# Retention output norm: the inverse root moved to GpSimd, with a new constant tile and a new semaphore

A Trainium2 kernel in raw Bass, reviewed for correctness before it was run.

## The reference

~~~python
import jax, jax.numpy as jnp
from jax import lax
import numpy as np
D_MODEL = 1024
BATCH = 1
SEQ = 512
DEPTH = 2
DEC_BATCH = 1
DEC_SEQ = 32
PAST_LEN = 512
CHUNK = 64
Q_BLOCK = 128
D_FF = 2816
N_SUB = 3
MLA_HEADS = 8
MLA_NOPE = 64
MLA_ROPE = 32
MLA_V = 64
Q_RANK = 256
KV_RANK = 128
MLA_IN = Q_RANK + KV_RANK + MLA_ROPE
RET_HEADS = 8
RET_DK = 64
RET_DV = 64
RET_IN = 2 * RET_HEADS * RET_DK + 2 * RET_HEADS * RET_DV
D_IN = MLA_IN + RET_IN
D_MIX = MLA_HEADS * MLA_V + RET_HEADS * RET_DV
ROPE_BASE = 10000.0
EPS = 1e-6
MLA_SCALE = (MLA_NOPE + MLA_ROPE) ** -0.5
RET_SCALE = RET_DK ** -0.5
NEG_INF = -1e30
kernel_name = "hybrid_mla_retention_streaming_step"
def rms_norm(x, g=None):
    xf = x.astype(jnp.float32)
    y = xf * lax.rsqrt(jnp.mean(jnp.square(xf), axis=-1, keepdims=True) + EPS)
    if g is not None:
        y = y * g.astype(jnp.float32)
    return y.astype(x.dtype)
def rope(x, pos):
    half = x.shape[-1] // 2
    inv = ROPE_BASE ** (-jnp.arange(half, dtype=jnp.float32) / half)
    ang = pos.astype(jnp.float32)[:, None] * inv[None, :]
    cos = jnp.cos(ang)[:, None, :]
    sin = jnp.sin(ang)[:, None, :]
    xf = x.astype(jnp.float32)
    x1, x2 = xf[..., :half], xf[..., half:]
    return jnp.concatenate([x1 * cos - x2 * sin, x2 * cos + x1 * sin], axis=-1).astype(x.dtype)
def swiglu(h, w1, w3, w2):
    return (jax.nn.silu(h @ w1) * (h @ w3)) @ w2
def modulated_pre(x, g, mods, j):
    return rms_norm(x, g) * (1.0 + mods[:, 3 * j + 1, None]) + mods[:, 3 * j, None]
def gated_post(x, o, g, mods, j, coef):
    return x + coef * mods[:, 3 * j + 2, None] * rms_norm(o, g)
def mla_project(z, pos, q_norm_g, kv_norm_g, w_uq, w_uk):
    b, s, _ = z.shape
    q_lat = rms_norm(z[..., :Q_RANK], q_norm_g)
    kv_lat = rms_norm(z[..., Q_RANK:Q_RANK + KV_RANK], kv_norm_g)
    k_pe = rope(z[..., Q_RANK + KV_RANK:MLA_IN][:, :, None, :], pos)[:, :, 0, :]
    q = (q_lat @ w_uq).reshape(b, s, MLA_HEADS, MLA_NOPE + MLA_ROPE)
    q_pe = rope(q[..., MLA_NOPE:], pos)
    q_abs = jnp.einsum('bshn,rhn->bshr', q[..., :MLA_NOPE],
                       w_uk.reshape(KV_RANK, MLA_HEADS, MLA_NOPE))
    return q_abs, q_pe, kv_lat, k_pe
def mla_attend(q_abs, q_pe, kv_lat, k_pe, q_pos, k_pos):
    s = jnp.einsum('bqhr,bkr->bhqk', q_abs, kv_lat) + jnp.einsum('bqhd,bkd->bhqk', q_pe, k_pe)
    s = s.astype(jnp.float32) * MLA_SCALE
    allowed = (k_pos[None, :] // CHUNK) <= (q_pos[:, None] // CHUNK)
    p = jax.nn.softmax(jnp.where(allowed, s, NEG_INF), axis=-1).astype(kv_lat.dtype)
    return jnp.einsum('bhqk,bkr->bqhr', p, kv_lat)
def mla_output(o_lat, w_uv):
    b, s = o_lat.shape[:2]
    o = jnp.einsum('bshr,rhv->bshv', o_lat, w_uv.reshape(KV_RANK, MLA_HEADS, MLA_V))
    return o.reshape(b, s, MLA_HEADS * MLA_V)
def ret_project(z, pos):
    b, s, _ = z.shape
    hk, hv = RET_HEADS * RET_DK, RET_HEADS * RET_DV
    q = rope(z[..., :hk].reshape(b, s, RET_HEADS, RET_DK), pos)
    k = rope(z[..., hk:2 * hk].reshape(b, s, RET_HEADS, RET_DK), pos) * RET_SCALE
    v = z[..., 2 * hk:2 * hk + hv].reshape(b, s, RET_HEADS, RET_DV)
    g = z[..., 2 * hk + hv:]
    return q, k, v, g
def retention_block(state, q, k, v):
    t = q.shape[1]
    log_g = jnp.log1p(-jnp.exp2(-5.0 - jnp.arange(RET_HEADS, dtype=jnp.float32)))
    n = jnp.arange(t, dtype=jnp.float32)
    diff = n[:, None] - n[None, :]
    decay = jnp.where(diff >= 0.0, jnp.exp(jnp.maximum(diff, 0.0)[None] * log_g[:, None, None]), 0.0)
    qf, kf, vf = q.astype(jnp.float32), k.astype(jnp.float32), v.astype(jnp.float32)
    scores = jnp.einsum('bnhd,bmhd->bhnm', qf, kf) * decay[None]
    o = jnp.einsum('bhnm,bmhv->bnhv', scores, vf)
    cross = jnp.exp((n + 1.0)[:, None] * log_g[None, :])
    o = o + jnp.einsum('bnhd,bhdv->bnhv', qf, state) * cross[None, :, :, None]
    k_dec = kf * jnp.exp((t - 1.0 - n)[:, None] * log_g[None, :])[None, :, :, None]
    new_state = jnp.exp(t * log_g)[None, :, None, None] * state + jnp.einsum('bmhd,bmhv->bhdv', k_dec, vf)
    return new_state, o
def ret_output(o, g):
    b, s = o.shape[:2]
    return rms_norm(o).reshape(b, s, RET_HEADS * RET_DV).astype(g.dtype) * jax.nn.silu(g)
def setup_inputs(seed: int = 0) -> dict:
    key = jax.random.key(seed)
    ks = jax.random.split(key, 24)
    f32 = jnp.float32
    nrm = lambda k, shape, scale: jax.random.normal(k, shape, f32) * scale
    return {
        'x_prompt': nrm(ks[0], (BATCH, SEQ, D_MODEL), 1.0),
        'x_sample': nrm(ks[1], (DEC_BATCH, DEC_SEQ, D_MODEL), 1.0),
        'cache_kv_latent': nrm(ks[2], (DEPTH, DEC_BATCH, PAST_LEN, KV_RANK), 1.0),
        'cache_k_rope': nrm(ks[3], (DEPTH, DEC_BATCH, PAST_LEN, MLA_ROPE), 1.0),
        'state_ret': nrm(ks[4], (DEPTH, DEC_BATCH, RET_HEADS, RET_DK, RET_DV), 0.5),
        'c_prompt': nrm(ks[5], (BATCH, D_MODEL), 1.0),
        'c_sample': nrm(ks[6], (DEC_BATCH, D_MODEL), 1.0),
        'ada_w': nrm(ks[7], (DEPTH, D_MODEL, 3 * N_SUB * D_MODEL), 0.3 * D_MODEL ** -0.5),
        'ada_b': nrm(ks[8], (DEPTH, 3 * N_SUB * D_MODEL), 0.02),
        'norm_pre': 1.0 + nrm(ks[9], (DEPTH, N_SUB, D_MODEL), 0.05),
        'norm_post': 1.0 + nrm(ks[10], (DEPTH, N_SUB, D_MODEL), 0.05),
        'ffn_w1': nrm(ks[11], (DEPTH, 2, D_MODEL, D_FF), D_MODEL ** -0.5),
        'ffn_w3': nrm(ks[12], (DEPTH, 2, D_MODEL, D_FF), D_MODEL ** -0.5),
        'ffn_w2': nrm(ks[13], (DEPTH, 2, D_FF, D_MODEL), D_FF ** -0.5),
        'w_in': nrm(ks[14], (DEPTH, D_MODEL, D_IN), D_MODEL ** -0.5),
        'q_norm': 1.0 + nrm(ks[15], (DEPTH, Q_RANK), 0.05),
        'kv_norm': 1.0 + nrm(ks[16], (DEPTH, KV_RANK), 0.05),
        'w_uq': nrm(ks[17], (DEPTH, Q_RANK, MLA_HEADS * (MLA_NOPE + MLA_ROPE)), Q_RANK ** -0.5),
        'w_uk': nrm(ks[18], (DEPTH, KV_RANK, MLA_HEADS * MLA_NOPE), KV_RANK ** -0.5),
        'w_uv': nrm(ks[19], (DEPTH, KV_RANK, MLA_HEADS * MLA_V), KV_RANK ** -0.5),
        'w_out': nrm(ks[20], (DEPTH, D_MIX, D_MODEL), D_MIX ** -0.5),
    }
def reference(x_prompt, x_sample, cache_kv_latent, cache_k_rope, state_ret, c_prompt, c_sample,
              ada_w, ada_b, norm_pre, norm_post, ffn_w1, ffn_w3, ffn_w2,
              w_in, q_norm, kv_norm, w_uq, w_uk, w_uv, w_out):
    def mixer_prompt(h, l):
        b, s, _ = h.shape
        pos = jnp.arange(s, dtype=jnp.int32)
        z = h @ w_in[l]
        q_abs, q_pe, kv_lat, k_pe = mla_project(z[..., :MLA_IN], pos, q_norm[l], kv_norm[l], w_uq[l], w_uk[l])
        nb = s // Q_BLOCK
        qa = q_abs.reshape(b, nb, Q_BLOCK, MLA_HEADS, KV_RANK).swapaxes(0, 1)
        qp = q_pe.reshape(b, nb, Q_BLOCK, MLA_HEADS, MLA_ROPE).swapaxes(0, 1)
        qpos = pos.reshape(nb, Q_BLOCK)
        o_lat = lax.map(lambda a: mla_attend(a[0], a[1], kv_lat, k_pe, a[2], pos), (qa, qp, qpos))
        o_lat = o_lat.swapaxes(0, 1).reshape(b, s, MLA_HEADS, KV_RANK)
        o_mla = mla_output(o_lat, w_uv[l])
        q, k, v, g = ret_project(z[..., MLA_IN:], pos)
        nc = s // CHUNK
        to_blocks = lambda t: t.reshape(b, nc, CHUNK, *t.shape[2:]).swapaxes(0, 1)
        r0 = jnp.zeros((b, RET_HEADS, RET_DK, RET_DV), jnp.float32)
        r_fin, o_ret = lax.scan(lambda r, xs: retention_block(r, xs[0], xs[1], xs[2]), r0,
                                (to_blocks(q), to_blocks(k), to_blocks(v)))
        o_ret = ret_output(o_ret.swapaxes(0, 1).reshape(b, s, RET_HEADS, RET_DV), g)
        out = jnp.concatenate([o_mla, o_ret], axis=-1) @ w_out[l]
        return out, (kv_lat, k_pe, r_fin.astype(h.dtype))
    def mixer_sample(h, l):
        t = h.shape[1]
        pos = PAST_LEN + jnp.arange(t, dtype=jnp.int32)
        z = h @ w_in[l]
        q_abs, q_pe, kv_lat, k_pe = mla_project(z[..., :MLA_IN], pos, q_norm[l], kv_norm[l], w_uq[l], w_uk[l])
        kv_all = jnp.concatenate([cache_kv_latent[l].astype(kv_lat.dtype), kv_lat], axis=1)
        kpe_all = jnp.concatenate([cache_k_rope[l].astype(k_pe.dtype), k_pe], axis=1)
        k_pos = jnp.arange(PAST_LEN + t, dtype=jnp.int32)
        o_mla = mla_output(mla_attend(q_abs, q_pe, kv_all, kpe_all, pos, k_pos), w_uv[l])
        q, k, v, g = ret_project(z[..., MLA_IN:], pos)
        r_new, o_ret = retention_block(state_ret[l].astype(jnp.float32), q, k, v)
        o_ret = ret_output(o_ret, g)
        out = jnp.concatenate([o_mla, o_ret], axis=-1) @ w_out[l]
        return out, (kv_lat, k_pe, r_new.astype(h.dtype))
    def layer(x, c, l, mixer):
        mods = (jax.nn.silu(c) @ ada_w[l] + ada_b[l]).reshape(c.shape[0], 3 * N_SUB, D_MODEL)
        h = modulated_pre(x, norm_pre[l, 0], mods, 0)
        x = gated_post(x, swiglu(h, ffn_w1[l, 0], ffn_w3[l, 0], ffn_w2[l, 0]), norm_post[l, 0], mods, 0, 0.5)
        h = modulated_pre(x, norm_pre[l, 1], mods, 1)
        o, st = mixer(h, l)
        x = gated_post(x, o, norm_post[l, 1], mods, 1, 1.0)
        h = modulated_pre(x, norm_pre[l, 2], mods, 2)
        x = gated_post(x, swiglu(h, ffn_w1[l, 1], ffn_w3[l, 1], ffn_w2[l, 1]), norm_post[l, 2], mods, 2, 0.5)
        return x, st
    y_prompt, y_sample = x_prompt, x_sample
    lat_p, kpe_p, ret_p, lat_s, kpe_s, ret_s = [], [], [], [], [], []
    for l in range(DEPTH):
        y_prompt, (a, b_, r) = layer(y_prompt, c_prompt, l, mixer_prompt)
        lat_p.append(a); kpe_p.append(b_); ret_p.append(r)
        y_sample, (a, b_, r) = layer(y_sample, c_sample, l, mixer_sample)
        lat_s.append(a); kpe_s.append(b_); ret_s.append(r)
    new_kv_latent_prompt = jnp.stack(lat_p)
    new_k_rope_prompt = jnp.stack(kpe_p)
    new_state_ret_prompt = jnp.stack(ret_p)
    new_kv_latent_sample = jnp.stack(lat_s)
    new_k_rope_sample = jnp.stack(kpe_s)
    new_state_ret_sample = jnp.stack(ret_s)
    return (y_prompt, y_sample, new_kv_latent_prompt, new_k_rope_prompt, new_state_ret_prompt,
            new_kv_latent_sample, new_k_rope_sample, new_state_ret_sample)
_drawn_inputs = setup_inputs
def setup_inputs(seed=0):
    import zlib
    import numpy as np
    out = dict(_drawn_inputs(seed))
    spreads = {}
    factors = {'cache_k_rope': 3.931, 'norm_post': 3.379, 'q_norm': 8.0}
    for name, (base, spread) in spreads.items():
        noise = np.random.default_rng([zlib.crc32(name.encode()), seed]).standard_normal(out[name].shape)
        drawn = base * np.exp(spread * noise) if base else spread * noise
        out[name] = __import__('jax').numpy.asarray(drawn.astype(out[name].dtype))
    for name, factor in factors.items():
        out[name] = (out[name] * factor).astype(out[name].dtype)
    return out
~~~

## The kernel before

This version passed the check below.

Parts that the change does not touch are left out, as marked.

~~~python
from contextlib import ExitStack
import numpy as np
import concourse.bass as bass
from concourse import mybir
F32 = mybir.dt.float32
F32R = mybir.dt.float32r
BF16 = mybir.dt.bfloat16
ALU = mybir.AluOpType
ACT = mybir.ActivationFunctionType
AX = mybir.AxisListType
P = 128
D = 1024
DEPTH = 2
NP_, NS = 512, 32
T = NP_ + NS
HT = T // 2
TW = T + 4
HW = TW // 2
PAST = 512
D_FF = 2816
KD = D // P
FT = D_FF // P
HEADS = 8
NOPE, ROPE, VD = 64, 32, 64
Q_RANK, KV_RANK = 256, 128
RDK = 64
EPS = 1e-6
MLA_SCALE = float((NOPE + ROPE) ** -0.5)
RET_SCALE = float(RDK ** -0.5)
NEG = -1e30
DN_T = FT // 2
UP_C = 2 * FT
DN_C = 2 * KD
Z_EARLY = 5
Z_C = Z_EARLY + 16
UQ_C = 2
MIX_C = Z_C + UQ_C + 1 + KD
OUT_C0 = Z_C + UQ_C + 1
CH = UP_C + DN_C + MIX_C + UP_C + DN_C
FFN_C = (0, UP_C + DN_C + MIX_C)
MIX_C0 = UP_C + DN_C
assert CH % 2 == 0 and UP_C % 4 == 0 and DN_C % 4 == 0 and MIX_C % 4 == 0
MODS = 9 * KD
ADA_RING = 4
ADA_A = 48
ADA_B = 24
COL_A = 2 * ADA_A // ADA_RING + 8
COL_B = 2 * ADA_B // ADA_RING + 4
N_CONST = 9
TRI = 10 * P
TRI_AT = [P * j * (j + 1) // 2 for j in range(4)]
ST_AT = [0, 512, 896, 1152]
# ... lines 53 to 57 left out
def streaming_trunk(nc, a, o):
    ctx = ExitStack()
    with ctx:
        def sb(name, shape, dt=F32):
            return ctx.enter_context(nc.sbuf_tensor(name, shape, dt))
        def overlay(alternatives):
            made, size = {}, 0
            for group in alternatives:
                with ExitStack() as scope:
                    total = 0
                    for item in group:
                        if isinstance(item, list):
                            inner, more = overlay(item)
                            room = "room_" + next(iter(inner))
                            scope.enter_context(nc.sbuf_tensor(room, [P, more // 4], F32))
                            made.update(inner)
                            total += more
                        else:
                            name, shape, dt = item
                            made[name] = scope.enter_context(nc.sbuf_tensor(name, shape, dt))
# ... lines 78 to 80 left out
        def signal(name, per_layer, before=0):
            return Signal(ctx.enter_context(nc.semaphore(name)), per_layer, before)
# ... lines 83 to 91 left out
        wide_rinv = sb("wide_rinv", [P, TW])
        rinv = wide_rinv[:, 0:T]
        squares = sb("squares", [P, T])
        ones = sb("ones", [P, P])
        mods = sb("mods", [P, 2, MODS])
        mul_pre = sb("mul_pre", [P, 3, 2, KD])
        mul_post = sb("mul_post", [P, 3, 2, KD])
        row_max, neg_max, exp_sum, inv_sum = (sb(n, [P, 8]) for n in ("row_max", "neg_max", "exp_sum", "inv_sum"))
        acc = sb("acc", [P, 2, ADA_RING])
        gains = sb("gains", [P, 3])
        junk = [tmp_v[:, v, :].bitcast(BF16)[:, 0:D] for v in range(2)]
        ident = sb("ident", [P, P])
        own_keys = [tmp_s[:, 0, :], tmp_s[:, 1, :], tmp_v[:, 0, :], tmp_v[:, 1, :]]
        half_ones = sb("half_ones", [P, P])
        k_decay = sb("k_decay", [P, 4, 4, 2])
        k_decays = sb("k_decays", [NS, HEADS])
        cross = sb("cross", [P, 4, 2, NS])
        own_head = sb("own_head", [P, 4, NS])
        state_decay = sb("state_decay", [P, 4])
        ada_b = sb("ada_b", [P, DEPTH * MODS + 16])
        g_pre = sb("g_pre", [P, DEPTH * 3 * KD + KD])
        g_post = sb("g_post", [P, DEPTH * 3 * KD])
        g_lat = sb("g_lat", [P, DEPTH * 3])
        eps = sb("eps", [P, 1])
        neg_row = sb("neg_row", [P, 64])
        scratch = sb("scratch", [P, 24])
        hm, size = overlay([
            [("h_hi", [P, KD, TW], F32R), ("h_lo", [P, KD, TW], F32R)],
            [("ada_w", [P, ADA_RING, D], F32), ("ada_end", [P, KD * TW - ADA_RING * D], F32),
             ("o_ffn", [P, KD, T], F32)],
            [("decay", [P, HEADS, 512], F32), ("q_cross", [P, 4, 2, NS], F32), ("ret_ss", [NS, HEADS, NS], F32),
             ("k_toks", [NS, 4, P], F32), ("k_tok", [P, 4, P], F32), ("ret_st0", [P, 2, TRI], F32)],
            [("ret_root", [P, 4, T], F32)],
            [("mla_hi", [P, 4, T], F32R), ("mla_lo", [P, 4, T], F32R),
             ("ret_hi", [P, 4, T], F32R), ("ret_lo", [P, 4, T], F32R)],
        ])
        sb("h_space", [P, size // 4])
        h_hi, h_lo, o_ffn, ada_w = hm["h_hi"], hm["h_lo"], hm["o_ffn"], hm["ada_w"]
        decay, mla_hi, mla_lo, ret_hi, ret_lo = hm["decay"], hm["mla_hi"], hm["mla_lo"], hm["ret_hi"], hm["ret_lo"]
        um, size = overlay([
            [("u_hi", [P, FT, T], F32R), ("u_lo", [P, FT, T], F32R)],
            [("kv", [P, T], F32), ("kpe", [P, T], F32), ("q_nope", [P, 4, T], F32), ("q_pe", [P, 2, T], F32),
             ("ret_v", [P, 4, T], F32), ("ret_g", [P, 4, T], F32), ("kv_tok", [P, 5, P], F32),
             ("w_ukv", [P, 8, P], F32), ("state_in", [P, 4, VD], F32), ("state_p", [P, 4, VD], F32),
             [[("ret_q", [P, 4, T], F32), ("ret_k", [P, 4, T], F32), ("z_tmp", [P, 2, TW], F32),
               [[("kpe_swap", [P, T], F32), ("q_pe_swap", [P, 2, T], F32), ("rope_tab", [P, 4, T], F32)],
# ... lines 138 to 147 left out
        u_hi, u_lo, kv, kpe, q_nope, q_pe = (um[n] for n in ("u_hi", "u_lo", "kv", "kpe", "q_nope", "q_pe"))
        ret_v, ret_g, kv_tok, w_ukv, ret_q, ret_k = (
            um[n] for n in ("ret_v", "ret_g", "kv_tok", "w_ukv", "ret_q", "ret_k"))
        kpe_swap, q_pe_swap, rope_tab, v_tok, state_in, zq = (
            um[n] for n in ("kpe_swap", "q_pe_swap", "rope_tab", "v_tok", "state_in", "zq"))
        qn_hi, qn_lo, state_p, k_tok = um["qn_hi"], um["qn_lo"], um["state_p"], hm["k_tok"]
        ret_st = [hm["ret_st0"], um["ret_st1"]]
        z_tmp = um["z_tmp"]
        ret_root, q_cross, ret_ss, k_toks = hm["ret_root"], hm["q_cross"], hm["ret_ss"], hm["k_toks"]
        q_abs, q_abss, q_pes, pt, prob, o_lat = (um[n] for n in ("q_abs", "q_abss", "q_pes", "pt", "prob", "o_lat"))
        o_lats, cache_kv, cache_pe, cache_tok, o_mix = (
            um[n] for n in ("o_lats", "cache_kv", "cache_pe", "cache_tok", "o_mix"))
        ps = ctx.enter_context(nc.psum_tensor("ps", [P, 8, 512], F32))
        def pair(b):
            return ps[:, b:b + 2, 0:HT]
        def wide_pair(b):
            return ps[:, b:b + 2, 0:HW]
        def halves(t):
            return t.rearrange("p (t n) -> p t n", t=2)
        out_inv = pair(4)
        def c_psum(v):
            return ps[:, 4 + 2 * v:6 + 2 * v, :].rearrange("p b n -> p (b n)")
# ... lines 170 to 178 left out
        x_new = [signal(f"x_new{i}", 12, 4) for i in range(2)]
        x_sq = signal("x_sq", 24)
        sums = signal("sums", 3 * KD + 3, 2)
        sq_added = signal("sq_added", 3 * (KD - 1), 2)
        rooted = signal("rooted", 6)
        inverted = signal("inverted", 6)
        h_high = signal("h_high", 54)
        h_ready = signal("h_ready", 54)
        H_AT = (0, 18, 36)
        up_out = signal("up_out", 4 * FT, 4)
        up_silu = signal("up_silu", 4 * FT)
        up_mul = signal("up_mul", 4 * FT, 4)
        up_hi = signal("up_hi", 2 * FT)
        up_lo = signal("up_lo", 2 * FT, 2)
        out_ev = signal("out_ev", 24)
        out_sq = signal("out_sq", 24)
        z_mul = signal("z_mul", Z_C)
        z_ev = signal("z_ev", Z_C)
        m_sq = signal("m_sq", 7)
        m_sum = signal("m_sum", 7)
        m_root = signal("m_root", 6)
        m_inv = signal("m_inv", 6)
        q_scaled = signal("q_scaled", 2)
        q_high = signal("q_high", 2)
        q_low = signal("q_low", 2)
        kv_ready = signal("kv_ready", 1)
        tables = signal("tables", 16 * 2)
        decay_in = signal("decay_in", 16)
        caches = signal("caches", 16 * 3)
        rope = signal("rope", 57)
        uq_mm = signal("uq_mm", 6)
        gains_in = signal("gains_in", 1)
        uq_ev = signal("uq_ev", 8)
        ukv_in = signal("ukv_in", 1)
        tok_mm = signal("tok_mm", 7)
        tok_ev = signal("tok_ev", 7)
        kt_mm = signal("kt_mm", 5)
        kt_ev = signal("kt_ev", 5)
        rs_mm = signal("rs_mm", 16)
        rs_mul = signal("rs_mul", 16)
        ro_mm = signal("ro_mm", 4)
        ro_ev = signal("ro_ev", 4)
        ss_mm = signal("ss_mm", 1)
# ... lines 222 to 225 left out
        st_ev = signal("st_ev", 4 * 4)
        ret_prod = signal("ret_prod", 8)
        ret_high = signal("ret_high", 4)
        ret_low = signal("ret_low", 4)
        qa_mm = signal("qa_mm", HEADS)
        qa_ev = signal("qa_ev", HEADS)
        SU = 4 * HEADS + 2
# ... lines 233 to 250 left out
        c_act = signal("c_act", 0)
        filled = signal("filled", 0)
        y_out = signal("y_out", 0)
        ITEMS = [("p", 0), ("p", 1), ("p", 2), ("p", 3), ("s", 0), ("p", 4), ("p", 5), ("s", 1), ("p", 6), ("p", 7)]
        FIRST_UNIT = []
# ... lines 256 to 327 left out
                        sp.dma_start(o["kpe"][bass.ds(l, 1)].rearrange("a p n -> p (a n)"), kpe[0:ROPE, :]).then_inc(stored.sem, 16)
                        sp.wait_ge(st_ev.sem, st_ev.at(l, 16))
                        sp.dma_start(o["state_p"][bass.ds(l, 1)].rearrange("a p i v -> p (a i) v"), state_p[:, :, :])\
                            .then_inc(stored.sem, 16)
                        sp.dma_start(o["state_s"][bass.ds(l, 1)].rearrange("a p i v -> p (a i) v"), state_in[:, :, :])\
                            .then_inc(stored.sem, 16)
                        sp.wait_ge(ro_mm.sem, ro_mm.at(l, 4))
                        sp.dma_start(cache_kv[:, 0:PAST], a["cache_kv"][bass.ds(l, 1)].rearrange("a p n -> p (a n)"))\
                            .then_inc(caches.sem, 16)
                        sp.dma_start(cache_pe[:, 0:PAST], a["cache_pe"][bass.ds(l, 1)].rearrange("a p n -> p (a n)"))\
                            .then_inc(caches.sem, 16)
                        sp.dma_start(cache_tok[:, :, :], a["cache_tok"][bass.ds(l, 1)].rearrange("a p b r -> p (a b) r"))\
                            .then_inc(caches.sem, 16)
                ffn(l, 1)
            for new in x_new:
                sp.wait_ge(new.sem, new.at(DEPTH, 0))
            sp.dma_start(o["y"], x[:, :, :]).then_inc(y_out.sem, 16)
            sp.wait_ge(y_out.sem, 16)
            sp.wait_ge(stored.sem, stored.at(DEPTH, 0))
        @block.gpsimd
        def _(pool):
            for k in range(2):
                pool.memset(scratch[:, k:k + 1], 0.0).then_inc(lo_done.sem, 1)
                pool.memset(scratch[:, 14 + k:15 + k], 0.0).then_inc(sq_added.sem, 1)
            def low(l, c, slot, width):
                pool.wait_ge(hi_done.sem, hi_done.at(l, c + 1))
                pool.tensor_tensor(w_lo[:, slot, 0:width], raw[:, slot, 0:width], w_hi[:, slot, 0:width].bitcast(F32),
                                   ALU.subtract).then_inc(lo_done.sem, 1)
            def add_square(l, j, m, buf):
                pool.wait_ge(out_sq.sem, out_sq.at(l, j * KD + m + 1))
                pool.wait_ge(sq_added.sem, sq_added.at(l, j * (KD - 1) + m))
                pool.tensor_tensor(squares[:, :], squares[:, :], tmp_s[:, buf, :], ALU.add).then_inc(sq_added.sem, 1)
            def add_first_squares(l, j):
                pool.wait_ge(out_sq.sem, out_sq.at(l, j * KD + 2))
                pool.tensor_tensor(squares[:, :], tmp_s[:, 0, :], tmp_s[:, 1, :], ALU.add).then_inc(sq_added.sem, 2)
            def add_odd(l, j, m):
                pool.wait_ge(x_prod.sem, x_prod.at(l, j * KD + m + 1))
                pool.tensor_tensor(x[:, m, :], x[:, m, :], tmp_v[:, 1, :], ALU.add).then_inc(x_new[1].sem, 1)
            def turn_over(l, j, chunk):
                for k in range(2):
                    low(l, chunk + k, k, KD * P)
                if l or j:
                    for m in range(1, KD - 1, 2):
# ... lines 371 to 373 left out
            def ffn(l, s):
                turn_over(l, 2 * s, FFN_C[s])
                with pool.Fori(2, UP_C // 2) as i:
                    for k in range(2):
                        low(l, FFN_C[s] + i * 2 + k, k, KD * P)
                for i in range(3):
                    for k in range(2):
                        low(l, FFN_C[s] + UP_C + i * 2 + k, k, DN_T * P)
                add_first_squares(l, 2 * s)
                with pool.Fori(0, 2) as i:
                    for m in range(2):
                        for k in range(2):
                            low(l, FFN_C[s] + UP_C + i * 4 + 2 * (m + 3) + k, k, DN_T * P)
                        add_square(l, 2 * s, i * 2 + m + 2, m)
                for k in range(2):
                    low(l, FFN_C[s] + UP_C + 2 * (KD - 1) + k, k, DN_T * P)
                add_square(l, 2 * s, KD - 2, 0)
            for l in range(DEPTH):
                ffn(l, 0)
                turn_over(l, 1, MIX_C0)
                with pool.Fori(2, (OUT_C0 + 4) // 2) as i:
                    for k in range(2):
                        low(l, MIX_C0 + i * 2 + k, k, KD * P)
                add_first_squares(l, 1)
                for m in range(2, KD - 1):
                    if m < KD - 2:
                        low(l, MIX_C0 + OUT_C0 + m + 2, m % 2, KD * P)
                    add_square(l, 1, m, m % 2)
                ffn(l, 1)
            for m in range(1, KD - 1, 2):
                add_odd(DEPTH - 1, 2, m)
        @block.tensor
        def _(pe):
            pe.wait_ge(filled.sem, 1)
            for n, sig in enumerate((w_used, sums)):
                for k in range(2):
                    pe.matmul(ps[:, 2 * n + k, 0:P], ones[:, :], ones[:, :], start=True, stop=True).then_inc(sig.sem, 1)
            def tile3(bank, slot, kk, hi, lo, start, stop, half=HT):
                wh = w_hi[:, slot, kk * P:(kk + 1) * P]
                wl = w_lo[:, slot, kk * P:(kk + 1) * P]
                for t in range(2):
                    n = slice(t * half, (t + 1) * half)
                    pe.matmul(ps[:, bank + t, 0:half], wh, hi[:, n], start=start, stop=False)
                    pe.matmul(ps[:, bank + t, 0:half], wh, lo[:, n], start=False, stop=False)
                for t in range(2):
# ... lines 419 to 506 left out
            def mixer(l):
# ... lines 508 to 543 left out
                pe.wait_ge(ukv_in.sem, ukv_in.at(l, 1))
                pe.wait_ge(m_root.sem, m_root.at(l, 2))
                for b in range(5):
                    w = P if b < 4 else NS
# ... lines 548 to 631 left out
                for h in range(HEADS):
# ... lines 633 to 641 left out
                    if h % 2:
                        n = h // 2
                        if n >= 2:
                            pe.wait_ge(m_root.sem, m_root.at(l, 2 + n - 1))
                        elif n == 0:
                            pe.wait_ge(st_ev.sem, st_ev.at(l, 16))
# ... lines 648 to 681 left out
                def turned(n):
                    kind, h = ITEMS[n]
                    if n == 0:
                        pe.wait_ge(m_root.sem, m_root.at(l, 6))
                    for j in range(4 if kind == "p" else 1):
                        u = FIRST_UNIT[n] + j
# ... lines 688 to 756 left out
        def _(act):
# ... lines 758 to 771 left out
            def pre_scale(l, j, next_chunk):
                act.wait_ge(columns.sem, columns.at(l, COL_A if j else 0))
                for v in range(2):
                    c = 3 * j * KD
                    nc.scalar.copy(h_hi[:, :, T + 2 * v:T + 2 * v + 2],
                                   mods[:, v, c:c + KD].unsqueeze(2).to_broadcast([P, KD, 2])).then_inc(h_high.sem, 1)
                high(l, next_chunk + 1, 1, KD * P)
                def scaled(m):
# ... lines 780 to 817 left out
            def out_tiles(l, j, chunk0, per_tile, chunk_tiles, o_buf):
                def tile(m, mm, i2, next_chunk=None):
# ... lines 820 to 827 left out
                    act.wait_ge(sq_added.sem, sq_added.at(l, j * (KD - 1) + m - 1))
                    nc.scalar.activation(halves(tmp_s[:, mm, :]), pair(2 * mm), ACT.Square).then_inc(out_sq.sem, 1)
                    act.wait_ge(columns.sem, columns.at(l, (6, COL_A, COL_A + 6)[j]))
                    for t in range(2):
# ... lines 832 to 850 left out
            def mixer(l):
                pre_scale(l, 1, MIX_C0)
                def z_out(z, buf, dst, func=ACT.Identity):
                    act.wait_ge(z_mul.sem, z_mul.at(l, z + 1))
                    nc.scalar.activation(dst[:, 0:NP_], z_tmp[:, buf, 0:NP_], func, bias=z_tmp[:, buf, T:T + 1])
# ... lines 856 to 860 left out
                for z in range(Z_EARLY):
# ... lines 862 to 869 left out
                    if z == 3:
                        act.wait_ge(m_sum.sem, m_sum.at(l, 2))
                        root_of(l, m_root, 0, 6, Q_RANK)
                def latents_high():
                    act.wait_ge(m_sum.sem, m_sum.at(l, 3))
                    act.wait_ge(q_scaled.sem, q_scaled.at(l, 2))
                    root_of(l, m_root, 1, 4, KV_RANK)
                    for k in range(2):
                        nc.scalar.copy(qn_hi[:, k, :], tmp_v[:, k, :]).then_inc(q_high.sem, 1)
                late = [t[:, 2 * i + k, :] for pair_of in ((ret_q, ret_k), (ret_v, ret_g))
                        for i in range(2) for t in pair_of for k in range(2)]
                for n in range(16):
                    z = Z_EARLY + n
                    high(l, MIX_C0 + z + 2, z % 2, KD * P)
                    z_out(z, z % 2, late[n], ACT.Silu if n in (10, 11, 14, 15) else ACT.Identity)
                    if n == 0:
                        latents_high()
                uq_dst = [q_nope[:, n, :] for n in range(4)] + [q_pe[:, n, :] for n in range(2)] + \
                         [q_pe_swap[:, n, :] for n in range(2)]
                for n in range(8):
# ... lines 890 to 896 left out
                    else:
                        act.wait_ge(uq_mm.sem, uq_mm.at(l, n - n // 4 + 1))
                    nc.scalar.copy(halves(uq_dst[n]), pair(2 * (n % 2))).then_inc(uq_ev.sem, 1)
                high(l, MIX_C0 + OUT_C0, OUT_C0 % 2, KD * P)
                for n in range(7):
                    act.wait_ge(tok_mm.sem, tok_mm.at(l, n + 1))
                    if n < 5:
                        w = P if n < 4 else NS
                        nc.scalar.copy(v_tok[0:w, n, :], ps[0:w, 4 + n % 4, :])\
                            .then_inc(tok_ev.sem, 1)
                    elif n == 5:
                        nc.scalar.copy(kv_tok[:, 0:4, :].rearrange("p a n -> p (a n)"), ps[:, 5, :]).then_inc(tok_ev.sem, 1)
                    else:
                        nc.scalar.copy(kv_tok[0:NS, 4, :], ps[0:NS, 6, 0:P]).then_inc(tok_ev.sem, 1)
                high(l, MIX_C0 + OUT_C0 + 1, 1, KD * P)
                act.wait_ge(so_mm.sem, so_mm.at(l, 1))
                nc.scalar.copy(ret_v[:, :, 512:T], ps[:, 7, 0:4 * NS].rearrange("p (a n) -> p a n", a=4))\
                    .then_inc(so_ev.sem, 1)
                for n in range(4):
                    act.wait_ge(ro_mm.sem, ro_mm.at(l, n + 1))
                    nc.scalar.copy(ret_v[:, n, 0:512], ps[:, 6 + n % 2, :]).then_inc(ro_ev.sem, 1)
                def norm_square(n):
                    act.wait_ge(ro_ev.sem, ro_ev.at(l, n + 1))
                    act.wait_ge(m_sum.sem, m_sum.at(l, 3 + n - 1))
                    square(3 + n, n % 2, ret_v[:, n, :])
                def norm_root(n):
                    act.wait_ge(m_sum.sem, m_sum.at(l, 3 + n + 1))
                    nc.scalar.activation(halves(ret_root[:, n, :]), pair(4 + 2 * (n % 2)), ACT.Sqrt,
                                         bias=eps[:, 0:1], scale=1.0 / VD).then_inc(m_root.sem, 1)
                act.wait_ge(so_ev.sem, so_ev.at(l, 1))
                norm_square(0)
                norm_square(1)
                for h in range(HEADS):
                    act.wait_ge(qa_mm.sem, qa_mm.at(l, h + 1))
                    nc.scalar.copy(q_abss[:, h, :], ps[:, 2 * (h % 2) + 1, 0:NS])
                    nc.scalar.copy(q_abs[:, h, :], ps[:, 2 * (h % 2), :]).then_inc(qa_ev.sem, 1)
                    if h in (1, 3, 5, 7):
                        norm_root(h // 2)
                        if h // 2 + 2 < 4:
                            norm_square(h // 2 + 2)
                def exponential(n, j):
                    kind, h = ITEMS[n]
                    u = FIRST_UNIT[n] + j
                    act.wait_ge(sc_max.sem, sc_max.at(l, 2 * u + 2))
                    if n >= 2 and j == 0:
                        act.wait_ge(at_mm.sem, at_mm.at(l, FIRST_UNIT[n - 1]))
                    if kind == "p":
                        w = (j + 1) * P
                        src, dst = ps[:, j, 0:w], prob[:, n % 2, TRI_AT[j]:TRI_AT[j] + w]
                    else:
                        src, dst = pair(0), halves(prob[:, n % 2, 0:T])
                    c = slice(4 * (n % 2) + j, 4 * (n % 2) + j + 1)
                    nc.scalar.activation(dst, src, ACT.Exp, bias=neg_max[:, c], scale=MLA_SCALE,
# ... lines 950 to 981 left out
            def ret_out(l, n):
                act.wait_ge(ret_prod.sem, ret_prod.at(l, 2 * n + 2))
                nc.scalar.copy(ret_hi[:, n, :], ret_v[:, n, :]).then_inc(ret_high.sem, 1)
            def heads_high(l, p):
                act.wait_ge(uv_mm.sem, uv_mm.at(l, p + 1))
                nc.scalar.copy(mla_hi[:, p, 0:512], ps[:, 7, :]).then_inc(uv_hi.sem, 1)
            act.wait_ge(filled.sem, 3)
            act.wait_ge(c_in.sem, 16)
            nc.scalar.activation(c_all[:, :, :], c_all[:, :, :], ACT.Silu).then_inc(c_act.sem, 1)
# ... lines 991 to 996 left out
        def _(dve):
            v_ = nc.vector
            GROUPS = (slice(0, NP_), slice(NP_, T))
            v_.memset(ones[:, :], 1.0).then_inc(filled.sem, 1)
            v_.memset(eps[:, :], EPS).then_inc(filled.sem, 1)
            v_.memset(neg_row[:, :], NEG / P).then_inc(filled.sem, 1)
            for k in range(2):
                v_.memset(scratch[:, 12 + k:13 + k], 0.0).then_inc(up_lo.sem, 1)
            for k in range(4):
                v_.memset(scratch[:, 16 + k:17 + k], 0.0).then_inc(up_mul.sem, 1)
                v_.memset(scratch[:, 20 + k:21 + k], 0.0).then_inc(up_out.sem, 1)
            v_.memset(wide_rinv[:, T:TW], 1.0).then_inc(filled.sem, 1)
            def ada_group(l, land_n, n0, done0, cols, before_group=0, first_ffn=False):
                for t in range(ADA_RING):
# ... lines 1011 to 1040 left out
            def pre_columns(l, j, layer_of):
                for v in range(2):
                    c = (3 * j + 1) * KD
                    v_.scalar_tensor_tensor(out=mul_pre[:, j, v, :], in0=mods[:, v, c:c + KD], scalar=1.0,
                                            in1=g_pre[:, bass.ds(layer_of * 3 * KD + j * KD, KD)],
                                            op0=ALU.add, op1=ALU.mult).then_inc(columns.sem, 1)
            def post_columns(l, j):
                for v in range(2):
                    c = (3 * j + 2) * KD
                    v_.scalar_tensor_tensor(out=mul_post[:, j, v, :], in0=mods[:, v, c:c + KD],
                                            scalar=1.0 if j == 1 else 0.5,
                                            in1=g_post[:, bass.ds(l * 3 * KD + j * KD, KD)],
                                            op0=ALU.mult, op1=ALU.mult).then_inc(columns.sem, 1)
            def turn_over(post, pre):
                if post is not None:
                    l, j, o_buf = post
                    dve.wait_ge(rooted.sem, rooted.at(l, 2 * j + 2))
                    v_.reciprocal(out_inv, halves(root[:, :])).then_inc(inverted.sem, 1)
                    dve.wait_ge(inverted.sem, inverted.at(l, 2 * j + 2))
                    dve.wait_ge(out_ev.sem, out_ev.at(l, (j + 1) * KD))
# ... lines 1061 to 1069 left out
                if pre is not None:
# ... lines 1071 to 1085 left out
                    dve.wait_ge(rooted.sem, rooted.at(l, 2 * j + 1))
                    v_.reciprocal(rinv[:, :], root[:, :]).then_inc(inverted.sem, 1)
            def ffn(l, s):
                with dve.Fori(0, FT // 2) as i:
                    for f in range(2):
# ... lines 1091 to 1102 left out
                        for v, at in enumerate(GROUPS):
                            v_.scalar_tensor_tensor(out=wide_v[:, f, at], in0=wide_v[:, f, at],
                                                    scalar=wide_v[:, f, T + 2 * v:T + 2 * v + 1], in1=wide_s[:, f, at],
                                                    op0=ALU.add, op1=ALU.mult).then_inc(up_mul.sem, 1)
                        dve.wait_ge(up_hi.sem, up_hi.at(l, n + 1))
                        at = bass.ds(i * 2 + f, 1)
# ... lines 1109 to 1132 left out
            def mixer(l):
# ... lines 1134 to 1141 left out
                def invert_latent(n):
                    dve.wait_ge(m_root.sem, m_root.at(l, n + 1))
                    v_.reciprocal(root[:, :], root[:, :]).then_inc(m_inv.sem, 1)
                    dve.wait_ge(m_inv.sem, m_inv.at(l, n + 1))
                v_.tensor_copy(gains[:, :], g_lat[:, bass.ds(l * 3, 3)]).then_inc(gains_in.sem, 1)
                for z in range(4):
# ... lines 1148 to 1151 left out
                for k in range(2):
                    v_.scalar_tensor_tensor(out=tmp_v[:, k, :], in0=zq[:, k, :], scalar=gains[:, k:k + 1], in1=root[:, :],
                                            op0=ALU.mult, op1=ALU.mult).then_inc(q_scaled.sem, 1)
                z_scaled(5)
                invert_latent(1)
                z_scaled(6)
                v_.scalar_tensor_tensor(out=kv[:, :], in0=kv[:, :], scalar=gains[:, 2:3], in1=root[:, :],
                                        op0=ALU.mult, op1=ALU.mult).then_inc(kv_ready.sem, 1)
                for k in range(2):
                    dve.wait_ge(q_high.sem, q_high.at(l, k + 1))
# ... lines 1162 to 1180 left out
                for g in range(2):
                    for t in (ret_q, ret_k):
# ... lines 1183 to 1188 left out
                        turn(tmp_v[:, 0, :], a1, sin, ALU.mult)
                        turn(tmp_v[:, 1, :], a2, cos, ALU.mult)
                        z_scaled(9 + 4 * g + (2 if t is ret_k else 0))
                        dve.wait_ge(rope.sem, rope.at(l, turns[0]))
# ... lines 1193 to 1201 left out
                for g in range(2):
                    turned_so_far()
                    rotate(q_pe[:, g, :], q_pe_swap[:, g, :])
                v_.tensor_tensor(q_cross[:, :, :, :], ret_q[:, :, 512:T].unsqueeze(2).to_broadcast([P, 4, 2, NS]),
                                 cross[:, :, :, :], ALU.mult).then_inc(ss_mul.sem, 1)
                dve.wait_ge(kt_mm.sem, kt_mm.at(l, 1))
                v_.tensor_tensor(k_toks[:, :, :].rearrange("p g (h d) -> p (g h) d", h=2),
                                 ps[0:NS, 5, :].rearrange("p (g d) -> p g d", g=HEADS),
                                 k_decays[:, :].unsqueeze(2).to_broadcast([NS, HEADS, RDK]), ALU.mult)\
                    .then_inc(kt_ev.sem, 1)
                dve.wait_ge(ss_mm.sem, ss_mm.at(l, 1))
                dve.wait_ge(decay_in.sem, decay_in.at(l, 16))
                v_.tensor_tensor(ret_ss[:, :, :].rearrange("p (i g) n -> p g i n", g=2),
                                 ps[0:NS, 0:2, 0:4 * NS].rearrange("p g (i n) -> p g i n", i=4),
                                 decay[0:NS, :, 0:NS].rearrange("p (i g) n -> p g i n", g=2), ALU.mult)\
                    .then_inc(ss_mul.sem, 1)
                def decayed(n):
# ... lines 1219 to 1223 left out
                    v_.tensor_tensor(ret_st[i % 2][:, :, ST_AT[b]:ST_AT[b] + w], ps[:, 2 * (b % 2):2 * (b % 2) + 2, 0:w],
                                     decay[:, 2 * i:2 * i + 2, 0:w], ALU.mult).then_inc(rs_mul.sem, 1)
                for i in range(4):
                    decayed(4 * i)
# ... lines 1228 to 1230 left out
                    v_.tensor_tensor(k_tok[:, :, :].rearrange("p b (h d) -> p b h d", h=2),
                                     ps[:, 4, :].rearrange("p (b h d) -> p b h d", b=4, h=2),
                                     k_decay[:, i, :, :].unsqueeze(3).to_broadcast([P, 4, 2, RDK]), ALU.mult)\
                        .then_inc(kt_ev.sem, 1)
                    decayed(4 * i + 1)
                    decayed(4 * i + 2)
                    decayed(4 * i + 3)
                    dve.wait_ge(st_mm.sem, st_mm.at(l, i + 1))
                    for hh in range(2):
                        r = slice(64 * hh, 64 * hh + 64)
                        v_.tensor_copy(state_p[r, i, :], ps[r, 5, hh * VD:(hh + 1) * VD]).then_inc(st_ev.sem, 1)
                        v_.scalar_tensor_tensor(out=state_in[r, i, :], in0=state_in[r, i, :],
                                                scalar=state_decay[r, i:i + 1],
                                                in1=ps[r, 5, P + hh * VD:P + (hh + 1) * VD],
                                                op0=ALU.mult, op1=ALU.add).then_inc(st_ev.sem, 1)
                dve.wait_ge(ro_mm.sem, ro_mm.at(l, 4))
                v_.tensor_copy(cache_kv[:, PAST:T], kv[:, 512:T]).then_inc(cache_new.sem, 1)
                v_.tensor_copy(cache_pe[:, PAST:T], kpe[:, 512:T]).then_inc(cache_new.sem, 1)
                dve.wait_ge(rope.sem, rope.at(l, 57))
                for g in range(2):
                    v_.tensor_tensor(q_pes[:, g, :, :], q_pe[:, g, 512:T].unsqueeze(1).to_broadcast([P, 4, NS]),
                                     own_head[:, :, :], ALU.mult).then_inc(cache_new.sem, 1)
                def ret_prods(n):
                    dve.wait_ge(m_root.sem, m_root.at(l, 2 + n + 1))
                    if n:
                        dve.wait_ge(ret_prod.sem, ret_prod.at(l, 2 * n))
                    v_.reciprocal(rinv[:, :], ret_root[:, n, :]).then_inc(m_inv.sem, 1)
                    dve.wait_ge(m_inv.sem, m_inv.at(l, 2 + n + 1))
                    v_.tensor_tensor(ret_v[:, n, :], ret_v[:, n, :], rinv[:, :], ALU.mult).then_inc(ret_prod.sem, 1)
                    dve.wait_ge(ret_prod.sem, ret_prod.at(l, 2 * n + 1))
                    v_.tensor_tensor(ret_v[:, n, :], ret_v[:, n, :], ret_g[:, n, :], ALU.mult).then_inc(ret_prod.sem, 1)
                def ret_lows(n):
                    dve.wait_ge(ret_high.sem, ret_high.at(l, n + 1))
                    v_.tensor_tensor(ret_lo[:, n, :], ret_v[:, n, :], ret_hi[:, n, :].bitcast(F32), ALU.subtract)\
                        .then_inc(ret_low.sem, 1)
                dve.wait_ge(m_sum.sem, m_sum.at(l, 7))
                for g in range(4):
                    v_.tensor_scalar(own_keys[g][:, 0:NP_], kpe[:, 0:NP_], own_head[:, g, 0:1], None, ALU.mult)\
                        .then_inc(own_in.sem, 1)
                def maximum(n, j):
                    kind, h = ITEMS[n]
                    u = FIRST_UNIT[n] + j
                    c = slice(4 * (n % 2) + j, 4 * (n % 2) + j + 1)
                    dve.wait_ge(sc_mm.sem, sc_mm.at(l, u + 1))
                    if kind == "p":
                        v_.reduce_max(row_max[:, c], ps[:, j, 0:(j + 1) * P], AX.X).then_inc(sc_max.sem, 1)
                    else:
                        v_.tensor_reduce(row_max[:, c], pair(0), AX.XY, ALU.max).then_inc(sc_max.sem, 1)
                    dve.wait_ge(sc_max.sem, sc_max.at(l, 2 * u + 1))
                    v_.tensor_scalar(neg_max[:, c], row_max[:, c], -MLA_SCALE, None, ALU.mult).then_inc(sc_max.sem, 1)
                def normal(u):
                    n = max(i for i in range(len(ITEMS)) if FIRST_UNIT[i] <= u)
# ... lines 1283 to 1285 left out
                    dve.wait_ge(sc_exp.sem, sc_exp.at(l, u + 1))
                    v_.reciprocal(inv_sum[:, c], exp_sum[:, c]).then_inc(sc_norm.sem, 1)
                    dve.wait_ge(sc_norm.sem, sc_norm.at(l, 2 * u + 1))
                    v_.tensor_scalar(prob[:, n % 2, at:at + w], prob[:, n % 2, at:at + w], inv_sum[:, c], None, ALU.mult)\
                        .then_inc(sc_norm.sem, 1)
                def latents_out(n):
# ... lines 1292 to 1341 left out
OUTS = {"y": (P, KD, T), "kv": (DEPTH, P, T), "kpe": (DEPTH, ROPE, T),
# ... lines 1343 to 1372 left out
def kernel(**inputs):
# ... lines 1374 to 1376 left out
    L = DEPTH
# ... lines 1378 to 1397 left out
    cols = [np.arange(q0, pe0), np.tile(pe0 + np.arange(ROPE), 4), np.tile(pe0 + swap, 4)]
# ... lines 1399 to 1424 left out
    a["cache_pe"] = np.tile(pe.transpose(0, 2, 1), (1, 4, 1))
# ... lines 1426 to 1428 left out
    ins = {n: nc.dram_tensor(f"in_{n}", arrays[f"in_{n}"].shape, F32, kind="ExternalInput").ap() for n in a}
    outs = {n: nc.dram_tensor(f"out_{n}", shape, F32, kind="ExternalOutput").ap() for n, shape in OUTS.items()}
# ... lines 1431 to 1442 left out
~~~

## The change

The per-head retention norm no longer takes a square root on ScalarE and a reciprocal on VectorE. ScalarE now evacuates mean plus epsilon from PSUM with an `Identity` activation, and GpSimd raises it in place to the power -0.5 against a broadcast `minus_half` column. VectorE then multiplies `ret_v` by `ret_root` directly. This saves four reciprocals and seven same-engine waits per layer on VectorE, and it drops the `Sqrt` activations in the middle of attention.

~~~diff
--- before.py
+++ after.py
@@ -112,8 +112,9 @@
         g_pre = sb("g_pre", [P, DEPTH * 3 * KD + KD])
         g_post = sb("g_post", [P, DEPTH * 3 * KD])
         g_lat = sb("g_lat", [P, DEPTH * 3])
         eps = sb("eps", [P, 1])
+        minus_half = sb("minus_half", [P, 1])
         neg_row = sb("neg_row", [P, 64])
         scratch = sb("scratch", [P, 24])
         hm, size = overlay([
             [("h_hi", [P, KD, TW], F32R), ("h_lo", [P, KD, TW], F32R)],
@@ -196,9 +197,10 @@
         z_ev = signal("z_ev", Z_C)
         m_sq = signal("m_sq", 7)
         m_sum = signal("m_sum", 7)
         m_root = signal("m_root", 6)
-        m_inv = signal("m_inv", 6)
+        m_inv = signal("m_inv", 2)
+        ret_inv = signal("ret_inv", 4)
         q_scaled = signal("q_scaled", 2)
         q_high = signal("q_high", 2)
         q_low = signal("q_low", 2)
         kv_ready = signal("kv_ready", 1)
@@ -345,8 +347,9 @@
             sp.wait_ge(y_out.sem, 16)
             sp.wait_ge(stored.sem, stored.at(DEPTH, 0))
         @block.gpsimd
         def _(pool):
+            pool.memset(minus_half[:, :], -0.5).then_inc(filled.sem, 1)
             for k in range(2):
                 pool.memset(scratch[:, k:k + 1], 0.0).then_inc(lo_done.sem, 1)
                 pool.memset(scratch[:, 14 + k:15 + k], 0.0).then_inc(sq_added.sem, 1)
             def low(l, c, slot, width):
@@ -393,8 +396,12 @@
                 turn_over(l, 1, MIX_C0)
                 with pool.Fori(2, (OUT_C0 + 4) // 2) as i:
                     for k in range(2):
                         low(l, MIX_C0 + i * 2 + k, k, KD * P)
+                for n in range(4):
+                    pool.wait_ge(m_root.sem, m_root.at(l, 2 + n + 1))
+                    pool.tensor_tensor(ret_root[:, n, :], ret_root[:, n, :], minus_half[:, :].to_broadcast([P, T]), ALU.pow)\
+                        .then_inc(ret_inv.sem, 1)
                 add_first_squares(l, 1)
                 for m in range(2, KD - 1):
                     if m < KD - 2:
                         low(l, MIX_C0 + OUT_C0 + m + 2, m % 2, KD * P)
@@ -920,9 +927,9 @@
                     act.wait_ge(m_sum.sem, m_sum.at(l, 3 + n - 1))
                     square(3 + n, n % 2, ret_v[:, n, :])
                 def norm_root(n):
                     act.wait_ge(m_sum.sem, m_sum.at(l, 3 + n + 1))
-                    nc.scalar.activation(halves(ret_root[:, n, :]), pair(4 + 2 * (n % 2)), ACT.Sqrt,
+                    nc.scalar.activation(halves(ret_root[:, n, :]), pair(4 + 2 * (n % 2)), ACT.Identity,
                                          bias=eps[:, 0:1], scale=1.0 / VD).then_inc(m_root.sem, 1)
                 act.wait_ge(so_ev.sem, so_ev.at(l, 1))
                 norm_square(0)
                 norm_square(1)
@@ -1250,14 +1257,10 @@
                 for g in range(2):
                     v_.tensor_tensor(q_pes[:, g, :, :], q_pe[:, g, 512:T].unsqueeze(1).to_broadcast([P, 4, NS]),
                                      own_head[:, :, :], ALU.mult).then_inc(cache_new.sem, 1)
                 def ret_prods(n):
-                    dve.wait_ge(m_root.sem, m_root.at(l, 2 + n + 1))
-                    if n:
-                        dve.wait_ge(ret_prod.sem, ret_prod.at(l, 2 * n))
-                    v_.reciprocal(rinv[:, :], ret_root[:, n, :]).then_inc(m_inv.sem, 1)
-                    dve.wait_ge(m_inv.sem, m_inv.at(l, 2 + n + 1))
-                    v_.tensor_tensor(ret_v[:, n, :], ret_v[:, n, :], rinv[:, :], ALU.mult).then_inc(ret_prod.sem, 1)
+                    dve.wait_ge(ret_inv.sem, ret_inv.at(l, n + 1))
+                    v_.tensor_tensor(ret_v[:, n, :], ret_v[:, n, :], ret_root[:, n, :], ALU.mult).then_inc(ret_prod.sem, 1)
                     dve.wait_ge(ret_prod.sem, ret_prod.at(l, 2 * n + 1))
                     v_.tensor_tensor(ret_v[:, n, :], ret_v[:, n, :], ret_g[:, n, :], ALU.mult).then_inc(ret_prod.sem, 1)
                 def ret_lows(n):
                     dve.wait_ge(ret_high.sem, ret_high.at(l, n + 1))
~~~

## The check

The check is the build for the chip, then a run in the instruction-level simulator with its race detector on. The run must end, and the outputs must be finite and agree with the reference within bounds. The ways it can end:

A. it passes
B. a data race: two accesses to the same memory (SBUF, PSUM or DRAM) that nothing orders, a PSUM bank conflict among them
C. a semaphore race: a wait that different increments can meet, or an increment or clear that is not ordered with a wait and can change what the wait sees
D. deadlock or hang: instructions wait on each other for ever, whether the build finds the cycle, the simulator stops, or the run times out
E. NaN or inf turns up in an output or on the way
F. wrong values: finite, but they differ from the reference by more than the check allows
G. a read of memory that was never written or still holds another tile's data, or an access out of bounds
H. the build refuses the kernel: no space, an operand or instruction that the hardware rules do not allow, or a check of the builder such as low-precision accumulation
I. the chip stops the program with an error

## The review, before the run

**Start-up semaphore `filled` (least trust).** Before the change only VectorE incremented it, in a fixed order: `ones` gives 1, `eps` 2, `neg_row` 3 and the `wide_rinv` tail 4. Intermediate values therefore named tiles. `pe.wait_ge(filled.sem, 1)` meant that `ones` was written, and `act.wait_ge(filled.sem, 3)` meant that `ones`, `eps` and `neg_row` were.

The change adds `pool.memset(minus_half[:, :], -0.5).then_inc(filled.sem, 1)` as Pool's first instruction. Nothing orders it against the VectorE memsets. The value 1 can now come from Pool alone, and 3 from Pool plus `ones` and `eps`.

The Pool memset covers one element per partition, while `ones` covers 128, so Pool may well arrive first. PE would then run `pe.matmul(..., ones[:, :], ones[:, :], ...)` while `ones` is still being written. In either arrival order the wait has two possible sources. `ret_inv` is split from `m_inv`, and each of these two keeps one incrementing engine.

**`minus_half`.** Pool writes it and Pool reads it. No Pool wait on `filled` stands between the two, although the file elsewhere waits on its own semaphore for such reuse (`pool.wait_ge(sq_added.sem, ...)`). Each Q7 core touches only its own 16 partitions, so stale data is unlikely. There is no wait of its own between the two.

**Position of the pow loop on Pool.** It follows `pool.Fori(2, (OUT_C0 + 4) // 2)`. `OUT_C0` is 21+2+1 = 24, so `i` runs 2..13 and the last trip calls `low` on mixer chunks 26 and 27.
- Each `low` waits for `hi_done`. Chunk 26 uses slot 0, which chunk 24 (`OUT_C0`) holds until PE consumes it in output tile 0.
- The visible ScalarE code before attention raises `OUT_C0` and `OUT_C0 + 1` only.
- Output tile 0 contracts over `ret_hi`, and `ret_out` waits for `ret_prod`. That comes from `ret_prods`, which now waits for `ret_inv`.
- `ret_inv` comes from the Pool loop behind chunk 26. This closes a cycle: Pool, ScalarE `high`, PE tile 0, ScalarE `ret_out`, VectorE `ret_prods`, Pool.

The allocation of `w_hi` and the body of `high` are left out, but every slot index shown is 0 or 1. This is a second serious fault. It appears only deep in layer 0, long after the first waits on `filled`.

**`ret_root`.** ScalarE writes it and increments `m_root`. Pool waits for `m_root.at(l, 2 + n + 1)`, updates in place and increments `ret_inv`. VectorE waits for `ret_inv.at(l, n + 1)`. This chain is sound for n = 0..3.

**Overlay.** `ret_root` shares its base with `mla_hi` and `decay`. The last reader is still VectorE in `ret_prods`, so the earlier orderings against those tiles should carry over.

**Counts.** `m_inv` falls to 2 per layer, matching the two `invert_latent` calls. `ret_inv` is 4 per layer, matching four Pool instructions. The `ret_prod` total stays at 8.

**PSUM.** ScalarE still reads the same bank pairs and signals `m_root`, so PE's bank release is unchanged. Pool touches SBUF only, as the Trainium skill's "PSUM — Partial Sum Buffer" page requires.

**Removed VectorE waits.** `if n: dve.wait_ge(ret_prod.sem, ...)` protected `rinv`, which this path no longer writes. The wait between the two multiplications on `ret_v` remains.

**Numerics.** `(mean + eps) ** -0.5` equals the former reciprocal of the root, and the base is positive. The shapes are `[P, T]` on all operands through `to_broadcast`.

**Build.** Pow as a Pool `tensor_tensor` with a stride-0 operand is the only unusual instruction. One more semaphore and one column are small additions.

The `filled` ambiguity occurs at the first wait PE meets, before any chunk moves. A detector that checks waits during the run should stop there. If it tolerated mixed increments, the unordered access to `ones` or the Pool cycle would come next.

Chances: A 2%, B 14%, C 53%, D 24%, E 1%, F 1%, G 2%, H 3%, I 0%.

Forecast: C

## The result

The version failed with a semaphore race.

~~~text
SemaphoreRace: PE (I-1602) waits for semaphore $186 filled >= 1, which can be met by Pool (I-1098) (incremented it to 1) and also by DVE (I-11035) (incremented it to 2), DVE (I-11036) (incremented it to 3): on hardware the wait may pass after either.
~~~

## The repair

A later version passed the same check. Against the failing version:

~~~diff
--- before.py
+++ after.py
@@ -194,18 +194,19 @@
         out_ev = signal("out_ev", 24)
         out_sq = signal("out_sq", 24)
         z_mul = signal("z_mul", Z_C)
         z_ev = signal("z_ev", Z_C)
         m_sq = signal("m_sq", 7)
         m_sum = signal("m_sum", 7)
         m_root = signal("m_root", 6)
         m_inv = signal("m_inv", 2)
         ret_inv = signal("ret_inv", 4)
+        half_set = signal("half_set", 0)
         q_scaled = signal("q_scaled", 2)
         q_high = signal("q_high", 2)
         q_low = signal("q_low", 2)
         kv_ready = signal("kv_ready", 1)
         tables = signal("tables", 16 * 2)
         decay_in = signal("decay_in", 16)
         caches = signal("caches", 16 * 3)
         rope = signal("rope", 57)
         uq_mm = signal("uq_mm", 6)
@@ -342,19 +343,20 @@
                             .then_inc(caches.sem, 16)
                 ffn(l, 1)
             for new in x_new:
                 sp.wait_ge(new.sem, new.at(DEPTH, 0))
             sp.dma_start(o["y"], x[:, :, :]).then_inc(y_out.sem, 16)
             sp.wait_ge(y_out.sem, 16)
             sp.wait_ge(stored.sem, stored.at(DEPTH, 0))
         @block.gpsimd
         def _(pool):
-            pool.memset(minus_half[:, :], -0.5).then_inc(filled.sem, 1)
+            pool.memset(minus_half[:, :], -0.5).then_inc(half_set.sem, 1)
+            pool.wait_ge(half_set.sem, 1)
             for k in range(2):
                 pool.memset(scratch[:, k:k + 1], 0.0).then_inc(lo_done.sem, 1)
                 pool.memset(scratch[:, 14 + k:15 + k], 0.0).then_inc(sq_added.sem, 1)
             def low(l, c, slot, width):
                 pool.wait_ge(hi_done.sem, hi_done.at(l, c + 1))
                 pool.tensor_tensor(w_lo[:, slot, 0:width], raw[:, slot, 0:width], w_hi[:, slot, 0:width].bitcast(F32),
                                    ALU.subtract).then_inc(lo_done.sem, 1)
             def add_square(l, j, m, buf):
                 pool.wait_ge(out_sq.sem, out_sq.at(l, j * KD + m + 1))
@@ -388,25 +390,27 @@
                         for k in range(2):
                             low(l, FFN_C[s] + UP_C + i * 4 + 2 * (m + 3) + k, k, DN_T * P)
                         add_square(l, 2 * s, i * 2 + m + 2, m)
                 for k in range(2):
                     low(l, FFN_C[s] + UP_C + 2 * (KD - 1) + k, k, DN_T * P)
                 add_square(l, 2 * s, KD - 2, 0)
             for l in range(DEPTH):
                 ffn(l, 0)
                 turn_over(l, 1, MIX_C0)
-                with pool.Fori(2, (OUT_C0 + 4) // 2) as i:
+                with pool.Fori(2, (OUT_C0 + 2) // 2) as i:
                     for k in range(2):
                         low(l, MIX_C0 + i * 2 + k, k, KD * P)
                 for n in range(4):
                     pool.wait_ge(m_root.sem, m_root.at(l, 2 + n + 1))
                     pool.tensor_tensor(ret_root[:, n, :], ret_root[:, n, :], minus_half[:, :].to_broadcast([P, T]), ALU.pow)\
                         .then_inc(ret_inv.sem, 1)
+                for k in range(2):
+                    low(l, MIX_C0 + OUT_C0 + 2 + k, k, KD * P)
                 add_first_squares(l, 1)
                 for m in range(2, KD - 1):
                     if m < KD - 2:
                         low(l, MIX_C0 + OUT_C0 + m + 2, m % 2, KD * P)
                     add_square(l, 1, m, m % 2)
                 ffn(l, 1)
             for m in range(1, KD - 1, 2):
                 add_odd(DEPTH - 1, 2, m)
         @block.tensor
~~~

## Which parts matter

Each of these was run through the same check:

- only the part of the repair at lines 203 to 203 (from `q_scaled = signal("q_scaled", 2)`) of the failing version: failed with a semaphore race, as before
- only the part of the repair at lines 397 to 397 (from `with pool.Fori(2, (OUT_C0 + 4) // 2) as i:`) of the failing version: failed with a semaphore race, as before
- only the part of the repair at lines 404 to 404 (from `add_first_squares(l, 1)`) of the failing version: failed with a semaphore race, as before
- the repair without its part at lines 351 to 351 (from `pool.memset(minus_half[:, :], -0.5).then_inc(filled.sem, 1)`) of the failing version: failed with a semaphore race, as before
- the repair without its part at lines 397 to 397 (from `with pool.Fori(2, (OUT_C0 + 4) // 2) as i:`) of the failing version: deadlocked ("DeadlockException: Deadlock detected! / simulate(): machine quiescent with 30 timeline(s) still parked — deadlock: /   core 0 I-11781: parked on SemWait { wait: SyncWait { sync_type: semaphore, id: 135, ant_name: Some("ret_inv"), wait_mode: sem_ge_imm, wait_value: Some(1), wait_reg: None }, receive_overhead_ns: 7 }")
- the repair without its part at lines 404 to 404 (from `add_first_squares(l, 1)`) of the failing version: deadlocked ("DeadlockException: Deadlock detected! / simulate(): machine quiescent with 42 timeline(s) still parked — deadlock: /   core 0 I-12071: parked on SemWait { wait: SyncWait { sync_type: semaphore, id: 118, ant_name: Some("rooted"), wait_mode: sem_ge_imm, wait_value: Some(4), wait_reg: None }, receive_overhead_ns: 7 }")

## Why

**The fault.** `filled` is a counter whose intermediate values stand for particular tiles. VectorE increments it in one fixed order: `ones` is the first increment, `eps` the second, `neg_row` the third and the tail of `wide_rinv` the fourth. `pe.wait_ge(filled.sem, 1)` therefore used to mean that `ones` was written, and `act.wait_ge(filled.sem, 3)` that the first three tiles were.

The change makes Pool's first instruction `pool.memset(minus_half[:, :], -0.5).then_inc(filled.sem, 1)`. Nothing orders it against the VectorE memsets. In the simulated run Pool came first and brought the counter to 1. By code order the first VectorE increment, that of `ones`, brought it to 2, and that of `eps` brought it to 3. PE's wait for 1 could thus be met by Pool alone, while the matmuls behind it read `ones`. The tool names exactly these two sources, Pool (I-1098) and DVE (I-11035, I-11036).

**The second fault.** The failing version also holds a deadlock that its run never reached.
- In Pool's code, `pool.Fori(2, (OUT_C0 + 4) // 2)` stands before the pow loop. With `OUT_C0` = 24 its last trip, i = 13, calls `low` on mixer chunks 26 and 27, which waits for ScalarE's high parts.
- In VectorE's code, the wait for `ret_inv` in `ret_prods` stands before the `ret_prod` increments.
- On ScalarE, `ret_out` waits for `ret_prod`. The ScalarE lines that raise chunk 26 are left out; the visible ones go only as far as `OUT_C0 + 1`.

Pool thus waits for high parts that, by inference, come behind `ret_prod`, while VectorE waits for the pow results behind Pool's own wait.

**The repair.**
- Line 351, with the declaration at 203: `minus_half` now signals `half_set`. `filled` again has VectorE as its only incrementing engine, so each value names its tiles. This cures the ambiguity. Without the part at 351 the same race returns. The declaration alone changes nothing.
- Line 397: the loop ends after chunk 25, so the pow loop is reached before chunk 26 is needed. Without this part the run deadlocks with a waiter on `ret_inv` >= 1, the wait at the head of `ret_prods`. Pool's code up to that point is the failing version's apart from the semaphore and the wait on it, so it shows the second fault.
- Line 404: the two `low` calls taken out of the loop are put back after the pow loop. Without this part chunks 26 and 27 never get their low parts, and the run deadlocks on `rooted` >= 4. It is the other half of the move at 397, not a third fault.

**Not settled.** The added `pool.wait_ge(half_set.sem, 1)` orders Pool's write of `minus_half` before its read. It was never run apart from the new semaphore, so whether the check demands it is unknown. The failing version with only the `half_set` part applied was not run either. The deadlock message names only the waiter on `ret_inv`; Pool's own wait is inferred from the code and from the cure.

## On a chip

The race is real on a chip: the skill page "Trainium Architecture — The Big Picture" says that engines run in parallel and synchronise only through semaphores, so PE could read `ones` half written and ScalarE could pass 3 before `neg_row` is there. How much damage follows is not shown, since the start-up matmuls appear to serve only to raise `w_used` and `sums`, and the readers of `neg_row` are left out. The deadlock behind it rests on program order and would stop a chip as well, though no chip run is shown.

## The review in hindsight

The forecast and the cause were right. The deciding step was to write down what each value of `filled` meant before the change, and then ask which engine could now produce it: "The value 1 can now come from Pool alone, and 3 from Pool plus `ones` and `eps`." The tool reported that first case, with Pool's increment coming first as the review thought likely.

The review also found the deadlock by working out that the Pool loop runs to i = 13 and so reaches chunks 26 and 27 ahead of the pow loop. The run of the repair without its part at 397 bears this out. It ranked the two correctly as well, since the wait on `filled` is PE's first instruction, while the Pool loop comes only after `ffn(l, 0)` of layer 0.

Its remark that `minus_half` has no wait of its own between Pool's write and read matches a line of the repair, but no run shows whether the check would have objected.

## What to carry to other kernels

When a new instruction increments an existing semaphore, list every wait on it and what each waited value stood for. If the new increment comes from another engine and nothing orders it, values below the total stop naming particular events: give it a semaphore of its own, or order it.

When work that other engines wait for is put on an engine's queue, look at every wait ahead of it on that queue. If one of those is met only after the new work's result has been used, the queue deadlocks, even though the same early wait was harmless before.
